# A change to a kernel

A Trainium2 kernel in raw Bass. Each change is traced through the code before it is run; then its result is given, and at the end why.

## The inputs

From the reference program:

~~~python
D_MODEL = 1024
BATCH = 1
SEQ = 512
DEPTH = 2
DEC_BATCH = 8
DEC_SEQ = 4
PAST_LEN = 1024
PAGE_SIZE = 128
N_A_LAYERS = DEPTH // 2
N_B_LAYERS = DEPTH - N_A_LAYERS
CHUNK = 128
A_WIDTH = 3 * D_MODEL // 4
A_GROUPS = 4
A_GROUP_DIM = A_WIDTH // A_GROUPS
MEM_TOKENS = 256
MEM_HEADS = 4
MEM_HEAD_DIM = 64
MEM_WIDTH = MEM_HEADS * MEM_HEAD_DIM
HEAD_DIM = 64
NSA_HEADS = A_WIDTH // HEAD_DIM
NSA_KV_HEADS = 4
GQA_GROUP = NSA_HEADS // NSA_KV_HEADS
NSA_WIDTH = NSA_HEADS * HEAD_DIM
KV_WIDTH = NSA_KV_HEADS * HEAD_DIM
N_BRANCH = 3
CMP_BLOCK = 32
CMP_STRIDE = 16
CMP_RATIO = CMP_BLOCK // CMP_STRIDE
CMP_HIDDEN = 2 * HEAD_DIM
SEL_BLOCK = 64
SEL_TOPK = 16
WINDOW = 512
SEL_Q_BLOCK = 32
ROPE_THETA = 500000.0
ROPE_DIM = HEAD_DIM // 4
D_FF = 4 * D_MODEL
DEEPNORM_ALPHA = (2.0 * DEPTH) ** 0.25
DEEPNORM_BETA = (8.0 * DEPTH) ** -0.25
LN_EPS = 1e-5
NEG = -1e30
FORCE_BONUS = 1e4
kernel_name = "yoco_gmlp_nsa_memory_decoder_step"
~~~

The reference program's inputs, by name, type and shape:

~~~text
x_prompt: float32 [1, 512, 1024]
x_sample: float32 [8, 4, 1024]
cache_cmp_kv: float32 [80, 128, 2, 4, 64]
cache_slc_kv: float32 [80, 128, 2, 4, 64]
cache_win_kv: float32 [8, 512, 2, 4, 64]
cache_mem_kv: float32 [2, 8, 256, 2, 4, 64]
page_table: int32 [8, 8]
mem_prompt: float32 [1, 256, 1024]
w_in_a: float32 [1, 1024, 1792]
ln_v_g: float32 [1, 768]
ln_v_b: float32 [1, 768]
w_spatial: float32 [1, 4, 128, 128]
b_spatial: float32 [1, 4, 128]
w_out_a: float32 [1, 1024, 1024]
w_in_b: float32 [1, 1024, 1060]
w_out_b: float32 [1, 1024, 1024]
w_kv_shared: float32 [1024, 1536]
cmp_pe: float32 [32, 2, 64]
w_phi1: float32 [32, 2, 64, 128]
w_phi2: float32 [2, 128, 64]
w_mem_kv: float32 [2, 1024, 512]
ln1_g: float32 [2, 1024]
ln1_b: float32 [2, 1024]
ln2_g: float32 [2, 1024]
ln2_b: float32 [2, 1024]
w_up: float32 [2, 1024, 4096]
w_down: float32 [2, 4096, 1024]
~~~

## The kernel

This version passes the check below. Parts that the changes do not touch are left out, as marked.

~~~python
from contextlib import ExitStack
import numpy as np
import concourse.bass as bass
from concourse import mybir
F32 = mybir.dt.float32
F32R = mybir.dt.float32r
I32 = mybir.dt.int32
ACT = mybir.ActivationFunctionType
ALU = mybir.AluOpType
AX = mybir.AxisListType.X
P = 128
D = 1024
KD = D // P
SEQ, NB, DEC = 512, 8, 4
SAMP = NB * DEC
TOK = SEQ + SAMP
HALF = TOK // 2
NQT = SEQ // P
NT = NQT + 1
AW = 768
KA = AW // P
HD = 64
NH, NG, GQ = 12, 4, 3
FF = 4096
# ... lines 25 to 40 left out
SLOT = 2048
# ... lines 42 to 74 left out
def weight_slots(w):
# ... lines 76 to 82 left out
    def down(m, half, tile):
        rows = m[half * FF // 2:(half + 1) * FF // 2, tile * P:(tile + 1) * P]
# ... lines 85 to 99 left out
IN_B = [(0, 256), (256, 256), (512, 256), (768, 146), (914, 146)]
W_MEM, W_INA, W_OUTA, W_MLP0, W_KV, W_INB, W_OUTB, W_MLP1 = 0, 4, 11, 15, 47, 53, 58, 62
N_SLOTS = 94
T_MEM, T_INA, T_OUTA, T_MLP0 = 0, 8, 22, 30
T_KV = T_MLP0 + 2 * (16 + 8)
T_INB = T_KV + 30
T_OUTB = T_INB + 25
T_MLP1 = T_OUTB + 8
def build(nc, w, o, scratch):
    with ExitStack() as ctx:
# ... lines 110 to 118 left out
        def sem(name):
            return ctx.enter_context(nc.semaphore(name))
        ps = ctx.enter_context(nc.psum_tensor("ps", [P, 8, 512], F32))
        cst = sb("cst", [P, NCONST])
        resid = sb("resid", [P, KD, TOK])
        XPAD = KD * TOK + 96
        x_hi = sb("x_hi", [P, XPAD], F32R)
        x_lo = sb("x_lo", [P, XPAD], F32R)
        w_raw = sb("w_raw", [P, 2, SLOT])
# ... lines 128 to 137 left out
        mean = sb("mean", [P, TOK])
# ... lines 139 to 168 left out
        q_mem = [sb(f"q_mem{i}", [P, NB * P], F32, at=addr[x] + 4 * KA * TOK) for i, x in enumerate(("x_hi", "x_lo"))]
# ... lines 170 to 176 left out
        def x3(t):
            return t[:, 0:KD * TOK].rearrange("p (k t) -> p k t", k=KD)
        ident = cst[:, C_ID:C_ID + P]
        ones = cst[:, C_ONE:C_ONE + P]
        def region(t, at, *shape, parts=P):
            n = int(np.prod(shape))
            v = t[0:parts, at:at + n]
            names = "abcd"[:len(shape)]
            if len(shape) == 1:
                return v
            return v.rearrange(f"p ({' '.join(names)}) -> p {' '.join(names)}",
                               **{x: s for x, s in zip(names[:-1], shape[:-1])})
# ... lines 189 to 192 left out
        split_ready = sem("split_ready")
        tile_done = sem("tile_done")
        read_act = sem("read_act")
# ... lines 196 to 219 left out
        def out_of(t):
            n = sum(x == dve_reads[t] for x in dve_reads[:t + 1])
            return (read_dve if dve_reads[t] else read_act), n
        def load_slot(sp, s, lots):
            for parts, ks, src in lots:
                n = src.shape[-1]
                dst = w_raw[parts, s % 2, 0:slot_k(s) * n].rearrange("p (k c) -> p k c", c=n)
# ... lines 227 to 253 left out
        def feature_tile(pe, par, bank, c0, nk, width, src_hi, src_lo, late=None):
# ... lines 255 to 281 left out
        def pe_token_slot(pe, s, t0, n_tok_tiles, a_hi, a_lo, width):
            pe.wait_ge(split_ready, s + 1)
            wv_hi = w_hi[:, s % 2, 0:KD * width].rearrange("p (k c) -> p k c", c=width)
            wv_lo = w_lo[:, s % 2, 0:KD * width].rearrange("p (k c) -> p k c", c=width)
            for j in range(n_tok_tiles):
                t = t0 + j
                if t >= 2:
                    pe.wait_ge(*out_of(t - 2))
                terms = []
                for k in range(KD):
                    terms += split_terms(a_hi(k, j), a_lo(k, j), wv_hi[:, k, :], wv_lo[:, k, :])
                product(ps[:, 2 * (t % 2), 0:width], terms, tile_done)
# ... lines 294 to 304 left out
        ln_lo = sem("ln_lo")
# ... lines 306 to 320 left out
        def pool_sums(pool, src, par, ready, ready_at, ln, step, cols=slice(0, TOK)):
            pool.wait_ge(ready, ready_at)
            pool.wait_ge(sum1_done, sums_at(ln) + step)
            nc.gpsimd.tensor_tensor(sum1[:, cols], sum1[:, cols], src, ALU.add).then_inc(sum1_done, 1)
            pool.wait_ge(sq_ready, sum(LN_STEPS[:ln]) + step + 1)
            pool.wait_ge(sum2_done, sums_at(ln) + step)
            nc.gpsimd.tensor_tensor(sum2[:, cols], sum2[:, cols], sq[:, par, cols], ALU.add).then_inc(sum2_done, 1)
# ... lines 328 to 367 left out
        def half_no(j, half):
            return 16 * j + KD * half
# ... lines 370 to 379 left out
        def half_tile(pe, par, bank, c0, nk, width, src_hi, src_lo, half, midway=None):
# ... lines 381 to 391 left out
        def pe_tail(pe, j):
            tiles, per = tail_tiles(j), TAIL[j] // 2
            last = [W_OUTA + 2, W_MLP0 + 30, W_OUTB + 2, W_MLP1 + 30][j]
            if per == 2:
                nk, width, src_hi, src_lo = KD, 256, xk(x_hi), xk(x_lo)
            else:
                nk, width, src_hi, src_lo = 16, P, lambda k: h_hi[:, k, :], lambda k: h_lo[:, k, :]
            for i, (t, m) in enumerate(tiles):
                if i % per == 0:
                    pe.wait_ge(split_ready, last + i // per + 1)
                if i < 2:
                    pe.wait_ge(*out_of(t - 2))
                half_tile(pe, (last + i // per) % 2, tail_bank(j, i, 0), P * (i % per), nk, width, src_hi, src_lo,
                          0).then_inc(tail_done, 1)
            for i, (t, m) in enumerate(tiles):
# ... lines 407 to 411 left out
                half_tile(pe, (last + i // per) % 2, tail_bank(j, i, 1), P * (i % per), nk, width, src_hi, src_lo, 1,
                          midway).then_inc(tile_done, 1)
# ... lines 414 to 423 left out
        def tail_add(dve, j, i, half):
            t, m = tail_tiles(j)[i]
            r, out = resid[:, m, cols_of(half)], ps[:, tail_bank(j, i, half), 0:HALF]
            if half:
                dve.wait_ge(tile_done, t + 1)
# ... lines 429 to 437 left out
        def act_norm(act, j, half, m):
            cols = cols_of(half)
            act.wait_ge(scaled, KA + half_no(j, half) + m + 1)
            nc.scalar.activation(x_tile(x_hi, m)[:, cols] if j < 3 else resid[:, m, cols], resid[:, m, cols], ACT.Identity,
                                 bias=lnp[:, 16 * j + 8 + m:16 * j + 9 + m]).then_inc(ln_hi, 1)
        def act_tail(act, j):
# ... lines 444 to 466 left out
            if j < 3:
                for m in range(KD):
                    act.wait_ge(ln_lo, half_no(j, 1) + m + 1)
                    r = resid[:, m, cols_of(1)]
                    nc.scalar.activation(r, r, ACT.Identity, bias=lnp[:, 16 * j + 8 + m:16 * j + 9 + m]).then_inc(ln_whole, 1)
        def pool_tail(pool, j):
# ... lines 473 to 475 left out
            for half in range(2):
                pool.wait_ge(mean_ready, stat_no(j, half))
                for m in range(KD):
                    r = resid[:, m, cols_of(half)]
                    nc.gpsimd.tensor_tensor(r, r, mean[:, cols_of(half)], ALU.subtract).then_inc(centred, 1)
# ... lines 481 to 483 left out
            if j < 3:
                for m in range(KD):
                    pool.wait_ge(ln_lo, half_no(j, 0) + m + 1)
                    r = resid[:, m, cols_of(0)]
                    nc.gpsimd.tensor_scalar(r, r, lnp[:, 16 * j + 8 + m:16 * j + 9 + m], None, ALU.add).then_inc(ln_whole, 1)
        def dve_norm(dve, j, half, between=None):
            cols = cols_of(half)
            for m in range(KD + 2):
                if m == 4 and between is not None:
                    between()
                if m < KD:
                    r = resid[:, m, cols]
                    dve.wait_ge(centred, KA + half_no(j, half) + m + 1)
                    nc.vector.scalar_tensor_tensor(out=r, in0=r, scalar=lnp[:, 16 * j + m:16 * j + m + 1],
                                                   in1=rstd[:, cols], op0=ALU.mult, op1=ALU.mult).then_inc(scaled, 1)
                if m >= 2 and j < 3:
                    n = m - 2
                    dve.wait_ge(ln_hi, half_no(j, half) + n + 1)
                    nc.vector.scalar_tensor_tensor(out=x_tile(x_lo, n)[:, cols], in0=resid[:, n, cols],
                                                   scalar=lnp[:, 16 * j + 8 + n:16 * j + 9 + n],
                                                   in1=x_tile(x_hi, n)[:, cols].bitcast(F32), op0=ALU.add,
                                                   op1=ALU.subtract).then_inc(ln_lo, 1)
# ... lines 506 to 527 left out
        MLP_W, MLP_T = (W_MLP0, W_MLP1), (T_MLP0, T_MLP1)
# ... lines 529 to 535 left out
        def pe_mlp(pe, l):
            for h in range(2):
                s0, t0 = MLP_W[l] + 16 * h, MLP_T[l] + 24 * h
                up_read, down_read = out_of(t0)[1], out_of(t0 + 16)[1]
                def up(i, first, last):
# ... lines 541 to 543 left out
                    for e in range(2):
                        pe.wait_ge(split_ready, s0 + e + 1 + 2 * i)
                        for n in range(2):
                            pe.wait_ge(read_act, up_read + 2 * e + n - 2 + 4 * i)
                            feature_tile(pe, (s0 + e) % 2, 2 * ((t0 + n) % 2), P * n, KD, 256, xk(x_hi), xk(x_lo))
                def down(i, first, last):
# ... lines 550 to 552 left out
                    for e in range(2):
                        pe.wait_ge(split_ready, s0 + 8 + e + 1 + 2 * i)
                        pe.wait_ge(read_dve, down_read + e - 2 + 2 * i)
                        if first and e == 1:
                            pe.wait_ge(*out_of(t0 + 15))
# ... lines 558 to 560 left out
                def first_slots():
                    def normed(half, midway=None):
                        par = s0 % 2
                        wv_hi, wv_lo = (x[:, par, :].rearrange("p (k c) -> p k c", c=256) for x in (w_hi, w_lo))
                        for k in range(KD):
                            if midway is not None and k == 4:
                                midway()
                            pe.wait_ge(ln_lo, half_no(2 * l, half) + k + 1)
                            for n in range(2):
# ... lines 570 to 575 left out
                                if half == 1 and k == KD - 1:
                                    mm.then_inc(tile_done, 1)
                    pe.wait_ge(split_ready, s0 + 1)
                    normed(0, lambda: pe_ln_half(pe, 2 * l, 1))
                    pe.wait_ge(split_ready, s0 + 2)
# ... lines 581 to 583 left out
                    for n in range(2):
                        half_tile(pe, (s0 + 1) % 2, 5 + 2 * ((t0 + n) % 2), P * n, KD, 256, xk(x_hi), xk(x_lo),
                                  1).then_inc(tile_done, 1)
                pe.wait_ge(*out_of(t0 - 1))
                each(pe, 4, up, False, h == 0)
                pe.wait_ge(*out_of(t0 + 14))
                pe.wait_ge(h_lo_ready, 32 * l + 16 * h + 13)
                each(pe, 4, down, h == 1, True)
        def act_mlp(act, l):
            for h in range(2):
                s0, t0, q0 = MLP_W[l] + 16 * h, MLP_T[l] + 24 * h, 32 * l + 16 * h
# ... lines 595 to 597 left out
                def up(i, first, last):
                    for e in range(2):
                        if not (first and e == 0):
                            split(i, e, 0, t0 + 2 * e + 4 * i)
                        for n in range(2):
                            t, q = t0 + 2 * e + n, q0 + 2 * e + n
                            act.wait_ge(tile_done, t + 1 + 4 * i)
                            act.wait_ge(sq_h_ready, max(q - 1, 0) + 4 * i)
                            bank = 2 * (t % 2) + (4 if first and e == 1 else 0)
                            nc.scalar.activation(halves(tmp[:, n, :]), ps[:, bank:bank + 2, 0:HALF],
                                                 ACT.Relu).then_inc(read_act, 1)
                            act.wait_ge(read_act, out_of(t)[1] + 4 * i)
                            nc.scalar.activation(h_hi[:, bass.ds(4 * i + 2 * e + n, 1), :], tmp[:, n:n + 1, :],
                                                 ACT.Square).then_inc(h_hi_ready, 1)
                def down(i, first, last):
                    for e in range(2):
                        if not (last and e == 1):
                            split(i, e, 8, t0 + 16 + e + 2 * i)
                        if last:
                            continue
                        if h == 1:
                            t = t0 + 16 + e
                            act_square(act, resid[:, bass.ds(2 * i + e, 1), :], e, read_dve, out_of(t)[1] + 2 * i,
# ... lines 621 to 623 left out
        def dve_mlp(dve, l):
            for h in range(2):
                s0, t0, q0 = MLP_W[l] + 16 * h, MLP_T[l] + 24 * h, 32 * l + 16 * h
# ... lines 627 to 637 left out
                def down(i, first, last):
                    for e in range(2):
# ... lines 640 to 643 left out
                        t = t0 + 16 + e
                        dve.wait_ge(tile_done, t + 1 + 2 * i)
                        r = resid[:, bass.ds(2 * i + e, 1), :].rearrange("p a (h t) -> p (a h) t", h=2)
                        if h == 0:
                            dve.wait_ge(ln_whole, 16 * (2 * l + 1))
                            nc.vector.scalar_tensor_tensor(out=r, in0=r, scalar=ALPHA, in1=pair(t), op0=ALU.mult,
                                                           op1=ALU.add).then_inc(read_dve, 1)
                        else:
                            nc.vector.tensor_tensor(r, r, pair(t), ALU.add).then_inc(read_dve, 1)
                each(dve, 4, up, False, h == 0)
                each(dve, 4, down, h == 1)
        def pool_mlp(pool, l):
            pool_clear_sums(pool, 2 * l + 2)
            for h in range(2):
                t0, q0 = MLP_T[l] + 24 * h, 32 * l + 16 * h
                def up(i, first, last):
                    for e in range(2):
                        for n in range(2):
                            t, q = t0 + 2 * e + n, q0 + 2 * e + n
                            pool.wait_ge(read_act, out_of(t)[1] + 4 * i)
# ... lines 664 to 666 left out
                def down(i, first, last):
                    if last:
                        return
                    for e in range(2):
                        pool_sums(pool, resid[:, bass.ds(2 * i + e, 1), :].rearrange("p a t -> p (a t)"), e,
                                  read_dve, out_of(t0 + 16 + e)[1] + 2 * i, 2 * l + 2, 2 * i + e)
                each(pool, 4, up, False)
                if h == 1:
                    each(pool, 4, down, True)
        def sp_mlp(sp, l):
            m_up, m_down = w["w_up"][l].rearrange("(k p) n -> p k n", p=P), w["w_down"][l]
            for h in range(2):
                s0 = MLP_W[l] + 16 * h
                def up(i, first, last):
                    for e in range(2):
                        s = s0 + e
                        sp.wait_ge(split_ready, s - 1 + 2 * i)
                        dst = w_raw[:, s % 2, :].rearrange("p (k c) -> p k c", c=256)
                        sp.dma_start(dst, m_up[:, :, bass.ds(h * FF // 2 + 256 * e + 512 * i, 256)]).then_inc(raw_in[s % 2], 16)
                def down(i, first, last):
                    for e in range(2):
                        s = s0 + 8 + e
                        sp.wait_ge(split_ready, s - 1 + 2 * i)
                        dst = w_raw[:, s % 2, :].rearrange("p (k c) -> p k c", c=P)
                        rows = m_down[h * FF // 2:(h + 1) * FF // 2, bass.ds(P * e + 2 * P * i, P)]
                        sp.dma_start(dst, rows.rearrange("(k p) n -> p k n", p=P)).then_inc(raw_in[s % 2], 16)
                each(sp, 4, up, False)
                each(sp, 4, down, False)
        def sp_slots(sp, s0, n):
# ... lines 696 to 702 stand in the diff
        more_consts_in = sem("more_consts_in")
        half_in = sem("half_in")
        phi1_in = sem("phi1_in")
        phi1_b_in = sem("phi1_b_in")
        cmp_in = [sem("cmp_in_even"), sem("cmp_in_odd")]
        rows_ready = sem("rows_ready")
        turned = sem("turned")
        turned_act = sem("turned_act")
        turned_dve = sem("turned_dve")
        params_turned = sem("params_turned")
        params_read = sem("params_read")
        hidden = sem("hidden")
        gelued = sem("gelued")
        blocks = sem("blocks")
        blocks_read = sem("blocks_read")
        phi_hi_ready = sem("phi_hi_ready")
        phi_ready = [sem("phi_ready_keys"), sem("phi_ready_values")]
        cmp_raw = [xalt, walt]
        gel = region(arena, 16384, 2, 512)
        pe_row = region(small_rows, 3 * P, P, parts=1)
        phi1_values_in = sem("phi1_values_in")
        pe_rows = region(small_rows, 0, P, parts=32)
        ln_rows = region(small_rows, P, P, parts=76)
        pe_cols = region(small_rows, 2 * P, 32)
        def phi_tiles(t):
            return t[:, :].rearrange("p (l c n) -> p l c n", c=2, n=P)
# ... lines 729 to 731 left out
        def load_phi1(eng, dst, done):
            for e in range(2):
                src = w["w_phi1"].rearrange("(l e) c d n -> e d l c n", e=2)[e]
                for c in range(2):
                    eng.dma_start(dst[HD * e:HD * e + HD, :, c, :], src[:, :, c, :]).then_inc(done, 16)
# ... lines 737 to 775 left out
        def pool_stage0(pool):
            pool.wait_ge(rows_ready, 1)
            for h, done in enumerate((half_in, cmp_in[0])):
# ... lines 779 to 793 left out
        def pe_turn_group(pe, raw, n, n_str, first_wait):
            c, s = n // 8 % 2, n % 8
            at = raw[0:n_str, 0:STRIDE * ROW].rearrange("p (s e x) -> p s e x", s=8, e=2)
# ... lines 797 to 868 left out
        def pe_compress_hidden(pe, q, src, wts, n0, n_seq, n_str):
            for c in range(2):
# ... lines 871 to 876 left out
                for s in range(8):
                    nc.tensor.matmul(out, wts[:, s, c, :], src[:, c, s, :], start=s == 0, stop=False,
                                     skip_group_check=True)
                for s in range(8):
                    nxt = src[:, c, s, :].rearrange("p (a n) -> p a n", n=n_str)[:, :, 1:n_str]
                    mm = nc.tensor.matmul(out1, wts[:, 8 + s, c, :], nxt, start=False, stop=s == 7,
                                          skip_group_check=True)
                mm.then_inc(hidden, 1)
        def act_compress_gelu(act, q, dst, cols, cs=(0, 1)):
# ... lines 886 to 947 left out
        def act_stage0(act):
            def phi(c):
                act.wait_ge(phi1_values_in if c else phi1_in, 32)
                nc.scalar.activation(phi_tiles(phi_hi)[:, :, c, :], phi_tiles(phi_raw)[:, :, c, :], ACT.Copy).then_inc(phi_hi_ready, 1)
# ... lines 952 to 967 left out
        def dve_stage0(dve):
            def phi(c):
                dve.wait_ge(phi_hi_ready, c + 1)
                lo, raw, hi = (phi_tiles(t)[:, :, c, :] for t in (phi_lo, phi_raw, phi_hi))
                nc.vector.tensor_tensor(lo, raw, hi.bitcast(F32), ALU.subtract).then_inc(phi_ready[c], 1)
# ... lines 973 to 986 left out
            nc.vector.tensor_scalar(rows_c[:, 1:4], pages_c[:, 1:4], float(PAGE // STRIDE), cst[:, C_K8:C_K8 + 1],
                                    ALU.mult, ALU.add).then_inc(rows_ready, 1)
# ... lines 989 to 1004 left out
            for q in range(1, 5):
                if q == 4:
                    dve.wait_ge(more_consts_in, 16)
                    dve.wait_ge(pages_in, 16 * (3 + NB))
                    nc.vector.tensor_scalar(rows_s[:, :], pages_s[:, :], float(PAGE // 8), cst[:, C_K16:C_K16 + 1],
                                            ALU.mult, ALU.add).then_inc(rows_ready, 1)
# ... lines 1011 to 1033 left out
        def pool_stage1(pool):
            pool.wait_ge(turned, 48)
            pool.dma_start(x_rows[:, 0:4, :], w["x_prompt"][0].rearrange("(j p) d -> p j d", p=P)).then_inc(rows_in, 16)
            pool.dma_start(x_rows[0:SAMP, 4, :], w["x_sample"].rearrange("b t d -> (b t) d")).then_inc(rows_in, 16)
# ... lines 1038 to 1060 left out
        def act_stage1(act):
            for n in range(10, 14):
                act.wait_ge(x_turned, n + 1)
                k = 4 * (n % 2)
                nc.scalar.activation(m_hi[:, k:k + 4, (n - 10) // 2 * P:((n - 10) // 2 + 1) * P],
                                     ps[:, 4 + n % 4, :].rearrange("p (k m) -> p k m", k=4), ACT.Copy).then_inc(mem_hi_ready, 1)
            for s in range(W_MEM, W_MEM + 4):
# ... lines 1068 to 1071 left out
                if s in (W_MEM + 1, W_MEM + 2):
                    k = s - W_MEM - 1
                    nc.scalar.activation(x3(x_hi)[:, 4 * k:4 * k + 4, :], resid[:, 4 * k:4 * k + 4, :],
                                         ACT.Copy).then_inc(x_hi_ready, 1)
                for j in range(2):
                    t = 2 * s + j
                    act.wait_ge(tile_done, t + 1)
                    nc.scalar.activation(mkv[:, s // 2, j, 256 * (s % 2):256 * (s % 2) + 256],
                                         ps[:, 2 * (t % 2), 0:256], ACT.Copy).then_inc(read_act, 1)
            meet(act, 1)
        def dve_stage1(dve):
# ... lines 1083 to 1098 left out
            nc.vector.memset(x_lo[:, KD * TOK:XPAD].bitcast(F32), 0.0).then_inc(operands_ready, 1)
# ... lines 1100 to 1128 left out
        def pe_att(pe, att, sm, before=no_prep):
            duos = att["duos"]
            for k in range(len(duos) + VALUE_LAG):
# ... lines 1132 to 1153 left out
                if 0 <= v < len(duos) and duos[v]["block"] is None:
# ... lines 1155 to 1164 left out
                    for c in range(chunks):
                        for e in range(2):
                            mm = nc.tensor.matmul(ps[HD * e:HD * e + HD, u["out"] % 2, cols], u["v"](c, e), pt_place(att, u, e)[:, c, :],
                                                  start=u["opens"] and c == 0, stop=u["last"] and c == chunks - 1,
                                                  skip_group_check=True)
                    mm.then_inc(sm["summed"], 1)
        def att_copy(eng, e, att, sm, v):
# ... lines 1172 to 1175 left out
            dst = att["ptc"][u["block"]][:, e, :, :] if u["block"] is not None else \
# ... lines 1177 to 1331 left out
        def act_mem_key(act, M, sm, b):
# ... lines 1333 to 1335 left out
            nc.scalar.activation(M["kt"][:, b % 2, :, :], ps[:, M["key_bank"] + b % 2, :].rearrange("p (t m) -> p t m", t=2),
                                 ACT.Copy).then_inc(sm["kt_ready"], 1)
# ... lines 1338 to 1341 left out
        def act_mem_sums(act, M, sm):
            act.wait_ge(sm["summed"], M["past"]["summed"] + 1)
            nc.scalar.activation(M["sums"][:, 0:8 * P].rearrange("p (b c) -> p b c", b=2), ps[0:8, 0:2, :],
                                 ACT.Copy).then_inc(sm["exp_done"], 1)
        def dve_mem_queries(dve, M, sm):
            dve.wait_ge(sm["q_ready"], M["past"]["q_ready"] + 1)
            for h in range(NG):
                e, tt = h % 2, h // 2
                dst = strided(M["q"][tt][HD * e:HD * e + HD, 0, 4 * h:4 * h + 1], (P + 16, NB), (1, DEC))
# ... lines 1351 to 1431 left out
        def pool_stage2(pool):
# ... lines 1433 to 1438 left out
            pool.wait_ge(*out_of(7))
# ... lines 1440 to 1450 left out
            for m in range(KA):
                nc.gpsimd.tensor_tensor(v_t[:, m, :], v_t[:, m, :], mean[:, :], ALU.subtract).then_inc(centred, 1)
# ... lines 1453 to 1458 left out
        def pe_stage2(pe):
# ... lines 1460 to 1472 left out
            pe.wait_ge(*out_of(T_OUTA - 1))
# ... lines 1474 to 1516 left out
        def act_stage2(act):
            for s in range(W_INA, W_INA + 7):
                act_split(act, s + 1)
                for n in range(2):
                    t = T_INA + 2 * (s - W_INA) + n
                    x = t - T_INA
                    act.wait_ge(tile_done, t + 1)
                    dst = (u_t[:, x, :] if x < KA else v_t[:, x - KA, :] if x < 2 * KA else qm_a[:, x - 2 * KA, :])
                    nc.scalar.activation(halves(dst), pair(t), ACT.Gelu_apprx_tanh if x < 2 * KA else ACT.Copy).then_inc(read_act, 1)
# ... lines 1526 to 1537 left out
            for n in range(KA):
                act.wait_ge(gated, n + 1)
                nc.scalar.activation(x_tile(x_hi, n), u_t[:, n, :], ACT.Copy).then_inc(gated_hi, 1)
# ... lines 1541 to 1544 left out
        def dve_stage2(dve):
# ... lines 1546 to 1557 left out
            dve.wait_ge(*out_of(T_OUTA - 1))
# ... lines 1559 to 1569 left out
            for n in range(10):
# ... lines 1571 to 1573 left out
                width = 512 if part == 0 else AW - 512
                nc.vector.tensor_copy(v_rows[0:m, j, 512 * part:512 * part + width],
                                      ps[0:m, 4 + n % 4, 0:width]).then_inc(vt_read, 1)
# ... lines 1577 to 1607 left out
        def sp_stage2(sp):
            sp.wait_ge(tile_done, tiles_through(W_OUTA - 1))
# ... lines 1610 to 1612 left out
            sp.dma_start(o["gmlp_v"][0].rearrange("b t c -> (b t) c"), v_rows[0:SAMP, 4, :]).then_inc(v_out, 16)
# ... lines 1614 to 1616 left out
        def act_out(act, l):
            s0, t0 = (W_OUTA, T_OUTA) if l == 0 else (W_OUTB, T_OUTB)
# ... lines 1619 to 1625 left out
        def dve_out(dve, l):
            s0, t0 = (W_OUTA, T_OUTA) if l == 0 else (W_OUTB, T_OUTB)
            for s in range(s0, s0 + 2):
                dve_split(dve, s + 1)
                for n in range(2):
                    m = 2 * (s - s0) + n
                    dve.wait_ge(tile_done, t0 + m + 1)
                    if l:
                        dve.wait_ge(ln_whole, 16 * 2)
                    nc.vector.scalar_tensor_tensor(out=halves(resid[:, m, :]), in0=halves(resid[:, m, :]), scalar=ALPHA,
                                                   in1=pair(t0 + m), op0=ALU.mult, op1=ALU.add).then_inc(read_dve, 1)
            dve_split(dve, s0 + 3)
            dve_tail(dve, 2 * l)
        def pool_out(pool, l):
            t0 = T_OUTA if l == 0 else T_OUTB
# ... lines 1641 to 1652 left out
        q_rows = region(arena, 0, 5, AW)
        k_rows = region(arena, 3840, 2, 5, 256)
        v_bank = region(arena, 6400, 5, 2, 256)
        gm = region(arena, 8960, 5, 292)
# ... lines 1657 to 1660 left out
        def q_place(head):
            g, r = divmod(head, GQ)
            return (g // 2 * GQ + r) * 2 + g % 2
        Q_RUNS = [[(0, 3), (3, 1)], [(4, 2), (6, 2)], [(8, 1), (9, 3)]]
        def x_tok(t):
            return lambda k, j: t[:, k * TOK + j * P:k * TOK + (j + 1) * P]
        def rope(dve, v, pitch, heads):
# ... lines 1668 to 1677 left out
            nc.vector.tensor_tensor(b, t[2], t[3], ALU.add).then_inc(roped, 1)
# ... lines 1679 to 1681 left out
        def turn_list():
            def key_groups(br, buf):
                gr = [[(k_rows[:, buf, j, pr * P:(pr + 1) * P], P, j * P) for j in range(NQT)] for pr in range(2)]
                return gr + [[(k_rows[0:SAMP, buf, NQT, pr * P:(pr + 1) * P], SAMP, pr * SAMP) for pr in range(2)]]
            q = [[(q_rows[:, j, x * P:(x + 1) * P], P, j * P) for j in range(NQT)] for x in range(KA)]
            q += [[(q_rows[0:SAMP, NQT, x * P:(x + 1) * P], SAMP, x * SAMP) for x in range(KA)]]
            m = [[(gm[:, j, 36 + tt * P:36 + (tt + 1) * P], P, j * P) for j in range(NQT)] for tt in range(2)]
            m += [[(gm[0:SAMP, NQT, 36 + tt * P:36 + (tt + 1) * P], SAMP, tt * SAMP) for tt in range(2)]]
# ... lines 1690 to 1693 left out
        def pe_turn(pe, x):
            for i, group in enumerate(TURNS[x]):
# ... lines 1696 to 1701 left out
        def act_turned(act, x, dsts):
            for i, (dst, cols) in enumerate(dsts):
# ... lines 1704 to 1706 left out
                if len(dst.shape) == 3:
                    src = src.rearrange("p (a t) -> p a t", t=SAMP)
                nc.scalar.activation(dst, src, ACT.Copy).then_inc(heads_read, 1)
        def key_dsts(br):
            return [(k_t[:, br - 1, pr, 0:SEQ], SEQ) for pr in range(2)] + [(k_t[:, br - 1, :, SEQ:TOK], 2 * SAMP)]
# ... lines 1712 to 1714 left out
        def pe_kv_first(pe):
            def place(p):
                return ps[:, kv_bank(p), 0:256]
            def terms_of(c, j, k):
                wv_hi, wv_lo = (x[:, (W_KV + c) % 2, :].rearrange("p (k c) -> p k c", c=256) for x in (w_hi, w_lo))
                return split_terms(x_tok(x_hi)(k, j), x_tok(x_lo)(k, j), wv_hi[:, k, :], wv_lo[:, k, :])
            def normed(p0, half, midway=None):
                for k in range(KD):
                    if midway is not None and k == 4:
                        midway()
                    pe.wait_ge(ln_lo, half_no(1, half) + k + 1)
                    for p in (p0, p0 + 1):
                        for x, (lhsT, rhs) in enumerate(terms_of(*KV_FIRST[p], k)):
                            mm = nc.tensor.matmul(place(p), lhsT, rhs, start=k == 0 and x == 0, stop=k == KD - 1 and x == 2)
                        if k == KD - 1:
                            mm.then_inc(tile_done, 1)
            def plain(p):
                if p >= 4:
                    pe.wait_ge(*out_of(T_KV + p - 4))
                product(place(p), [y for k in range(KD) for y in terms_of(*KV_FIRST[p], k)], tile_done)
            pe.wait_ge(*out_of(T_KV - 1))
            pe.wait_ge(split_ready, W_KV + 1)
            normed(0, 0, lambda: pe_ln_half(pe, 1, 1))
            pe.wait_ge(split_ready, W_KV + 2)
            plain(2)
            plain(3)
            pe.wait_ge(*out_of(T_KV + 1))
# ... lines 1742 to 1756 stand in the diff
            pe.wait_ge(roped, 4)
            pe_turn(pe, 2)
            pe_turn(pe, 3)
            meet(pe, 3)
        def act_kv(act, p):
# ... lines 1762 to 1767 stand in the diff
                    act_split(act, W_KV + 2)
                act_kv(act, p)
            for c in range(2, 6):
# ... lines 1771 to 1788 stand in the diff
                            to, at = q_place(first), 64 * (first - 4 * c)
                            ins = nc.scalar.activation(strided(q_rows[:, j, to * HD:to * HD + 1], (2 * HD, n), (1, HD)),
                                                       ps[:, 2 * (t % 2), at:at + n * HD].rearrange("p (h d) -> p h d", d=HD),
                                                       ACT.Copy)
                    else:
                        ins = nc.scalar.activation(gm[:, j, 146 * (c - 3):146 * (c - 2)], ps[:, 2 * (t % 2), 0:146], ACT.Copy)
                    ins.then_inc(read_act, 1)
                if c == 0:
                    act_turned(act, 1, key_dsts(2))
                if c == 3:
                    act.wait_ge(*out_of(T_INB + 19))
                    nc.scalar.activation(gm[:, :, 0:36], gm[:, :, 0:36], ACT.Sigmoid).then_inc(gates_ready, 1)
            act_turned(act, 2, [(q_t[:, x, 0:SEQ], SEQ) for x in range(KA)] + [(q_t[:, :, SEQ:TOK], KA * SAMP)])
# ... lines 1802 to 1807 stand in the diff
                if c % 2 == 0:
                    dve.wait_ge(*out_of(T_KV + (5 * c + 4 if c else 6)))
                    rope(dve, k_rows[:, {0: 0, 2: 0, 4: 1}[c], :, :], 256, NG)
            for c in range(4):
                dve_split(dve, W_INB + c + 1)
                if c == 2:
                    dve.wait_ge(*out_of(T_INB + 14))
                    rope(dve, q_rows, AW, NH)
            dve.wait_ge(heads_read, turn_base(2) + KA + 1)
            dve.wait_ge(q_bd_clear, 1)
            for g in range(NG):
                e, pr = g % 2, g // 2
                src = strided(q_t[HD * e:HD * e + HD, pr * GQ, SEQ:SEQ + 1], (DEC, NB), (TOK, GQ), (1, DEC))
                dst = strided(q_bd[HD * e:HD * e + HD, pr, 0, 12 * g:12 * g + 1], (QROWS, NB), (DEC, GQ), (1, DEC))
                nc.vector.tensor_copy(dst, src)
            meet(dve, 3)
        def pool_stage3(pool):
            nc.gpsimd.memset(q_bd[:, :, :, :], 0.0).then_inc(q_bd_clear, 1)
            names = ("cmp", "slc", "win")
            for c in range(6):
                br, kv = c // 2, c % 2
                if kv == 0:
                    pool.wait_ge(roped, br + 1)
                else:
                    pool.wait_ge(*out_of(T_KV + 5 * c + 4))
                src = v_bank[:, :, br - 1, :] if c in (3, 5) else k_rows[:, {0: 0, 1: 1, 2: 0, 4: 1}[c], :, :]
                done = kv_out[c] if c < 2 else outputs
                pool.dma_start(o[names[br] + "_p"].rearrange("(j p) v x -> v p j x", p=P)[kv], src[:, 0:4, :]).then_inc(done, 16)
                if br < 2:
                    dst = o[names[br] + "_s"][:, kv, :]
                    pool.dma_start(dst, src[0:SAMP, NQT, :]).then_inc(done, 16)
                else:
                    for b in range(NB):
                        pool.dma_start(o["win_s"][b, 512 - DEC:512, kv, :], src[DEC * b:DEC * b + DEC, NQT, :]).then_inc(outputs, 16)
            pool.wait_ge(sums_used, sums_used_by(3))
            for b in range(2):
                pool_mem_key(pool, 1, MB, mem_b, b)
            pool.wait_ge(gates_ready, 1)
            pool.dma_start(scratch, gm[0:SAMP, NQT, 0:36]).then_inc(gates_out, 16)
            pool.wait_ge(gates_out, 16)
            for b in range(NB):
                src = bass.AP(scratch.tensor, scratch.offset + DEC * 36 * b, [[3, NH], [36, DEC], [1, 3]])
                pool.dma_start(gs[:, b, :], src).then_inc(gates_in, 16)
            pool.wait_ge(roped, 4)
            for b in range(2, 4):
                pool_mem_key(pool, 1, MB, mem_b, b)
            meet(pool, 3)
        OUT_STAGE3 = 16 * (2 * 2 + 2 * (1 + NB))
# ... lines 1856 to 1879 left out
        s_turned, s_read_a, s_read_d, s_scored, s_max, s_exp, s_normed, s_summed, s_moved, s_sum_turned, s_out = (
            sem(f"s_{x}") for x in ("turned", "read_act", "read_dve", "scored", "max", "exp", "normed",
                                    "summed", "moved", "sum_turned", "out"))
        slc_places = [w_raw[:, :, :].rearrange("p a c -> p (a c)"), xalt[:, 0:4096], xalt[:, 4096:8192]]
# ... lines 1884 to 1889 left out
        p_new = region(walt, 4608, 2, SAMP, parts=QROWS)
# ... lines 1891 to 1894 left out
        pt_n = region(walt, 5248, 2, QROWS, parts=SAMP)
# ... lines 1896 to 1911 left out
        def nsa_att(duos, outs):
            def block_duo(p):
                def scores(bank):
                    for e in range(2):
                        yield (ps[:, bank + e, 0:384].rearrange("p (r i n) -> p r i n", i=NQT, n=32), ident_r,
                               strided(cmp_r[:, 0:1], (0, GQ), (32, NQT), (1, 32)), True, False)
                    for i in range(NQT):
                        for r in range(GQ):
                            at, q = 32 * (NQT * r + i), slice(i * P, (i + 1) * P)
                            for x, (a, b) in enumerate(((q_hi[p][:, r, q], kc_hi[:, p, :]), (q_hi[p][:, r, q], kc_lo[:, p, :]),
# ... lines 1922 to 1949 left out
            def block_values(p, i):
                def values(bank):
                    rows = slice(32 * i, 32 * i + 32)
# ... lines 1953 to 1960 left out
            for p in range(2):
                for i in TILES:
# ... lines 1963 to 1967 left out
                    rows, cols = slice(GQ * p, GQ * p + GQ), slice(i * P, (i + 1) * P)
# ... lines 1969 to 1987 left out
        def act_prep(act, k):
            if k == 0:
                nc.scalar.activation(kc_hi, kc_p[:, :, :], ACT.Copy)
                nc.scalar.activation(ident_r, ident, ACT.Copy)
                nc.scalar.activation(cmp_r, cst[:, C_CMP:C_CMP + P], ACT.Copy).then_inc(prep_hi, 1)
            if k in (5, 6):
                for e in range(2):
                    h = k - 5
                    nc.scalar.activation(halves_r[HD * e:HD * e + HD, h, :, :],
                                         strided(cst[HD * h:HD * h + HD, C_ID:C_ID + 1], (C_CAUS + 384 - C_ID, 2), (1, P)),
                                         ACT.Copy).then_inc(halves_ready, 1)
            for p, x in prep_steps(k):
                hi, raw, _, scale = prep_part(p, x)
                nc.scalar.activation(hi, raw, ACT.Copy, scale=scale).then_inc(prep_hi, 1)
        def dve_prep(dve, k):
# ... lines 2003 to 2005 left out
            for p, x in prep_steps(k):
                hi, raw, lo, scale = prep_part(p, x)
# ... lines 2008 to 2011 left out
        def v_parts(place, rows, n):
            raw, split = (x.rearrange("p (s x) -> p s x", s=n) for x in (place, rows[:, :]))
# ... lines 2014 to 2049 left out
        def pe_stage4(pe):
# ... lines 2051 to 2145 left out
            def values(b):
# ... lines 2147 to 2152 left out
                for c, parts in enumerate(chunks):
                    for x, v in enumerate(parts):
                        nc.tensor.matmul(ps[0:112, 7, at:at + 256], pt_s[:, c, :], v, start=c == 0 and x == 0, stop=False,
                                         skip_group_check=True)
# ... lines 2157 to 2225 left out
        def act_stage4(act):
# ... lines 2227 to 2237 left out
            def move_sums(b):
# ... lines 2239 to 2241 left out
                nc.scalar.activation(sums_s[:, b % 2, :], ps[0:112, 7, 256 * (b % 2):256 * (b % 2) + 256],
                                     ACT.Copy).then_inc(s_moved, 1)
# ... lines 2244 to 2277 left out
        def dve_stage4(dve):
# ... lines 2279 to 2380 left out
            for g in range(NG):
                e, pr = g % 2, g // 2
                src = strided(ps[HD * e:HD * e + HD, 3, 24 * pr + 12 * e:24 * pr + 12 * e + 1], (QROWS, NB), (DEC, GQ), (1, DEC))
                dst = strided(o_s[HD * e:HD * e + HD, pr * GQ, 0:1], (DEC, NB), (SAMP, GQ), (1, DEC))
# ... lines 2385 to 2523 left out
~~~

## The check

Each version is built for the chip and then run in the instruction-level simulator with its race detector on. The run must end, and the outputs must be finite and agree with the reference within bounds. A version can fail by a data race, a semaphore race, a deadlock, NaN or inf, wrong values, a read of memory that it has not written, or a refusal by the build. The simulator fills memory that was never written with NaN and refuses most reads of bytes that still belong to an earlier tile.

## Change 1, to the kernel above

~~~diff
--- before.py
+++ after.py
@@ -696,7 +696,10 @@
             for s in range(s0, s0 + n):
                 if s >= 2:
                     sp.wait_ge(split_ready, s - 1)
+                if W_KV + 4 <= s < W_INB + 7:
+                    sp.wait_ge(tile_done, T_KV + 5 * (s - 2 - W_KV) + 1)
                 load_slot(sp, s, slots[s])
+        x_whole = sem("x_whole")
         small_in = sem("small_in")
         pages_in = sem("pages_in")
         first_page_in = sem("first_page_in")
@@ -1742,15 +1745,31 @@
             normed(4, 1)
             for p in range(6, 10):
                 plain(p)
+        x_samples = region(mean, 0, KD, SAMP)
+        def quarters(width):
+            return [(g, c, min(c + -(-width // 4), width)) for g, c in enumerate(range(0, width, -(-width // 4)))]
+        def pe_samples_slot(pe, s, t, width):
+            pe.wait_ge(*out_of(t - 2))
+            raw = w_raw[:, s % 2, 0:KD * width].rearrange("p (k c) -> p k c", c=width)
+            for k in range(KD):
+                for g, c0, c1 in quarters(width):
+                    mm = nc.tensor.matmul(ps[SAMP * g:SAMP * g + SAMP, 2 * (t % 2), 0:c1 - c0], x_samples[:, k, :], raw[:, k, c0:c1],
+                                          start=k == 0, stop=k == KD - 1, skip_group_check=True)
+            mm.then_inc(tile_done, 1)
+        def pe_rows_slot(pe, s, t0, width):
+            pe.wait_ge(split_ready, s + 1)
+            pe_samples_slot(pe, s, t0, width)
+            pe_token_slot(pe, s, t0 + 1, NQT, x_tok(x_hi), x_tok(x_lo), width)
         def pe_stage3(pe):
             pe_kv_first(pe)
+            pe.wait_ge(x_whole, 1)
             for c in range(2, 6):
-                pe_token_slot(pe, W_KV + c, T_KV + 5 * c, 5, x_tok(x_hi), x_tok(x_lo), 256)
+                pe_rows_slot(pe, W_KV + c, T_KV + 5 * c, 256)
                 if c == 3:
                     pe.wait_ge(roped, 2)
                     pe_turn(pe, 0)
             for c in range(5):
-                pe_token_slot(pe, W_INB + c, T_INB + 5 * c, 5, x_tok(x_hi), x_tok(x_lo), IN_B[c][1])
+                pe_rows_slot(pe, W_INB + c, T_INB + 5 * c, IN_B[c][1])
                 if c == 0:
                     pe.wait_ge(roped, 3)
                     pe_turn(pe, 1)
@@ -1762,6 +1781,11 @@
             c, j = KV_FIRST[p]
             act.wait_ge(tile_done, T_KV + p + 1)
             nc.scalar.activation(k_rows[:, c, j, :], ps[:, kv_bank(p), 0:256], ACT.Copy).then_inc(read_act, 1)
+        def act_samples_slot(act, t, width, place):
+            act.wait_ge(tile_done, t + 1)
+            for g, c0, c1 in quarters(width):
+                ins = nc.scalar.activation(place(c0, c1), ps[SAMP * g:SAMP * g + SAMP, 2 * (t % 2), 0:c1 - c0], ACT.Copy)
+            ins.then_inc(read_act, 1)
         def act_stage3(act):
             for p in range(2, 10):
                 if p == 7:
@@ -1771,18 +1795,24 @@
                 act_split(act, W_KV + c + 1)
                 if c in (2, 4):
                     act.wait_ge(kv_out[0 if c == 2 else 1], 32)
-                for j in range(5):
-                    t = T_KV + 5 * c + j
+                rows = v_bank[:, :, c // 2 - 1, :] if c in (3, 5) else k_rows[:, {0: 0, 1: 1, 2: 0, 4: 1}[c], :, :]
+                act_samples_slot(act, T_KV + 5 * c, 256, lambda c0, c1: rows[0:SAMP, NQT, c0:c1])
+                for j in range(NQT):
+                    t = T_KV + 5 * c + 1 + j
                     act.wait_ge(tile_done, t + 1)
-                    dst = v_bank[:, j, c // 2 - 1, :] if c in (3, 5) else k_rows[:, {0: 0, 1: 1, 2: 0, 4: 1}[c], j, :]
-                    nc.scalar.activation(dst, ps[:, 2 * (t % 2), 0:256], ACT.Copy).then_inc(read_act, 1)
+                    nc.scalar.activation(rows[:, j, :], ps[:, 2 * (t % 2), 0:256], ACT.Copy).then_inc(read_act, 1)
                 if c == 3:
                     act_turned(act, 0, key_dsts(1))
             for c in range(5):
                 if c < 4:
                     act_split(act, W_INB + c + 1)
-                for j in range(5):
-                    t = T_INB + 5 * c + j
+                if c < 3:
+                    act_samples_slot(act, T_INB + 5 * c, 256, lambda c0, c1: q_rows[0:SAMP, NQT, q_place(4 * c + c0 // HD) * HD:
+                                                                                    (q_place(4 * c + c0 // HD) + 1) * HD])
+                else:
+                    act_samples_slot(act, T_INB + 5 * c, 146, lambda c0, c1: gm[0:SAMP, NQT, 146 * (c - 3) + c0:146 * (c - 3) + c1])
+                for j in range(NQT):
+                    t = T_INB + 5 * c + 1 + j
                     act.wait_ge(tile_done, t + 1)
                     if c < 3:
                         for first, n in Q_RUNS[c]:
@@ -1802,6 +1832,9 @@
             act_turned(act, 3, [(qm_b[:, x, 0:SEQ], SEQ) for x in range(2)] + [(qm_b[:, :, SEQ:TOK], 2 * SAMP)])
             meet(act, 3)
         def dve_stage3(dve):
+            dve.wait_ge(ln_lo, half_no(1, 1) + KD)
+            nc.vector.tensor_tensor(x_samples, x3(x_hi)[:, :, SEQ:TOK].bitcast(F32), x3(x_lo)[:, :, SEQ:TOK].bitcast(F32),
+                                    ALU.add).then_inc(x_whole, 1)
             for c in range(6):
                 if c:
                     dve_split(dve, W_KV + c + 1)
~~~

### Trace

**1. Hunks in order.**
- `sp_slots`: slots with `W_KV + 4 <= s < W_INB + 7` also wait on `tile_done` before `load_slot`. New semaphore `x_whole`.
- PE: `x_samples` is a view of `mean`. `quarters`, `pe_samples_slot` and `pe_rows_slot` are new. The sample tile comes first in each slot, into quadrants 0 to 3 of bank `2 * (t % 2)`, and four prompt tiles follow.
- ACT: `act_samples_slot` copies four quadrants into partitions 0:32 of row block `NQT` in `k_rows`, `v_bank`, `q_rows` or `gm`. The prompt loops shrink to `NQT`.
- DVE: writes `x_samples` = hi + lo and increments `x_whole`.

**2. Is `w_raw` held while PE reads it?** Formerly only the splitters read its weight slots. Now `raw = w_raw[:, s % 2, ...]` is a PE read, and `split_ready >= s - 1` no longer covers it. For s = W_KV+4 = 51 the new wait is T_KV + 5·2 + 1 = 89, the completion of tile T_KV+10 = 88, which is the sample tile of slot 49 in the same half. In the middle, s = W_INB+2 = 55 waits 78 + 5·6 + 1 = 109, tile T_INB = 108, the sample tile of slot 53. At the end, s = W_INB+6 = 59 waits 78 + 50 + 1 = 129, tile 128 = T_INB+20, the sample tile of slot 57. Slots 49 to 57 are exactly those PE reads raw. The count rises on the last matmul of that tile, and TensorE matmuls complete in program order. The bytes are protected. On the fill side, `pe.wait_ge(split_ready, s + 1)` precedes the read, and a split needs the landed load.

**3. Does the new SP wait make a cycle?** Before c = 3, ACT runs `act_split(W_KV + 4)`, needing load 51 and so tile 88 done. ACT read tile 88 in the c = 2 trip, so it is done. In general the split before slot c needs the sample tile of slot c-1, already read by ACT. DVE's split of the same slot waits on the same load. Its rope for c = 2 comes after `dve_split(W_KV + 3)` and needs tiles 88 to 92, none of which needs a load later than that split. PE's sample tile in slot c waits `out_of(t - 2)`, a tile of slot c-1 that ACT reads before asking for a later split. Nothing circles back.

**4. `x_samples`: ready, and free of other users?** DVE waits `ln_lo` at half_no(1,1) + 8 = 24 + 8 = 32, the last normalisation write of j = 1. Each `ln_lo` follows `ln_hi`, so ACT's x_hi is included; x_lo is DVE's own write, covered by the semaphore. Pool's subtraction reads `mean` and raises `centred`, on which `scaled` and then `ln_hi` depend, so those reads are over. DVE performed those increments before this stage, so it does not wait on itself. PE waits `x_whole` before the first use. The view takes 8·32 = 256 of 544 columns. Whether the temporaries of `rope` touch `mean` is in left-out lines.

**5. Is the matmul legal and right?** lhsT is [128, 32], rhs [128, 64] or at most 37 columns, both fp32 by their declarations. Output starts at 0, 32, 64 and 96; the Trainium skill's tensor engine page lists these four as column tile starts, and different column tiles may share a bank. Does one quarter's `start` wipe another's sum, since k is the outer loop? The PSUM page makes the cleared region bank × quadrant, and each quarter has its own quadrant. All four start at k = 0 and then accumulate. hi + lo reassembles x, and raw equals the split weights' sum, so the product agrees with the old one.

**6. Tile numbers and banks.** Slot c has sample t = T_KV+5c, then T_KV+5c+1 to T_KV+5c+4: five as before. Each has one `tile_done` and one `read_act`, the latter on the fourth copy only; ScalarE is strict FIFO. PE waits `out_of(t - 2)` in both routines, so tile 90 waits for 88's copies before reusing bank 0. For tile 88 the wait is on tile 86, as before the change; `kv_bank` is left out. Waits such as `out_of(T_INB + 14)` still mean the whole slot.

**7. Destinations.** `quarters(256)` gives 0, 64, 128, 192; for `q_rows`, head 4c+g goes to `q_place(4c+g)·64`, one head per quarter. c = 2, g = 3 gives head 11, in range. `quarters(146)` steps 37: 0–37, 37–74, 74–111, 111–146, covering all. `act.wait_ge(kv_out...)` still precedes the write into `k_rows`. The lambdas are called at once, so the loop variables are current. The copy from quadrant 3 to partitions 0:32 changes start partition; ScalarE operands each have their own start.

**8. Does any reader still touch partitions 32 to 127 of block 4?** Formerly all 128 partitions were written, by reading past the token edge. Now `rope(dve, q_rows, AW, NH)` has the whole `q_rows`, and `gm[:, :, 0:36]` Sigmoid reads all partitions of block 4, of which 32 to 127 get no write in this stage. `k_rows` is safe: `act_kv` writes `k_rows[:, c, j, :]` for both buffers, j = 4 presumably included in `KV_FIRST`.

For `q_rows` and `gm` the question is what lay there. They sit in `arena` at 0–3840 and 8960–10420. `gel` ends at 16384 + 1024 = 17408, exactly 2·16·544, the size of `h_hi` plus `h_lo`. That points to the MLP's hidden values lying over the arena on all 128 partitions, though the declarations are left out. If so, the stale data is finite and stays in its partitions, since rope and Sigmoid work lane by lane.

**9. Are those stale accesses ordered, and do they reach a result?** ACT's Sigmoid after DVE's `h_lo` write: PE waited `h_lo_ready` before the down products, and ACT waited for later `tile_done`. DVE's rope after ACT's `h_hi` and PE's reads: it waits `read_act`, behind `tile_done`. Consumers take `q_rows[0:SAMP, NQT, ...]`, `gm[0:SAMP, NQT, ...]` and `src[0:SAMP, NQT, :]`; none takes rows 32 upward.

**10. Weighing.** No certain fault appears. The riskiest new access is PE's read of `w_raw`, closed by `sp.wait_ge(tile_done, T_KV + 5 * (s - 2 - W_KV) + 1)`. The remaining doubts are the narrower write of block 4 under full-partition readers, which would give an unwritten read if the arena was not filled earlier, and hidden users of `mean`. The forecast is a pass.

Verdict before the run: it passes the check (chance of passing: 79 in 100).

### Result

The version read memory that it had not written, or went out of bounds.

~~~text
RuntimeError: Attempt to read data for sbuf tensor arena_56 (id: 13) accessed memory that's potentially conflicting with
  - h_hi_57 (line 117, 
~~~

## Trying a fix

Step 8 names the accesses but wrongly accepts stale data. The message refuses a read through `arena_56` of bytes still held by `h_hi_57`; it is cut after "line 117,". `act_samples_slot` now writes block 4 only on partitions 0:32, where the old copies wrote all 128. `rope(dve, q_rows, AW, NH)` then reads columns within 3072 to 3840 on every partition, so rows 32 up likely still belong to `h_hi`. The Sigmoid on `gm[:, :, 0:36]` has the same slip, and `v_bank` lost the same rows. `k_rows` was likely filled by `act_kv`. A repair can write these rows through the arena, after the MLP's last read and before those readers. Ahead of the `x_samples` add, its increment of `x_whole` orders the writes.

~~~diff
--- before.py
+++ after.py
@@ -1834,4 +1834,6 @@
         def dve_stage3(dve):
             dve.wait_ge(ln_lo, half_no(1, 1) + KD)
+            for rows in (q_rows[:, NQT, :], v_bank[:, NQT, :, :], gm[:, NQT, :]):
+                nc.vector.memset(rows, 0.0)
             nc.vector.tensor_tensor(x_samples, x3(x_hi)[:, :, SEQ:TOK].bitcast(F32), x3(x_lo)[:, :, SEQ:TOK].bitcast(F32),
                                     ALU.add).then_inc(x_whole, 1)
~~~

DVE has already waited in `tail_add` for the MLP's last tiles, so the zeros follow PE's reads of the hidden values. PE waits `x_whole`, ACT waits `tile_done`, and `rope` waits `read_act`, so copies and readers follow the zeros. No count changes. The risk is a left-out temporary in these columns, a detector that wants an increment on each memset, or a hidden user of `mean`. A pass is likelier than not. Chance of passing: 77 in 100.

The patched version passed the check.

The run confirms that zeroing block 4 through the arena satisfies the check; it was not run on a chip. This cures the refused read. The three memsets were tested only together, so the run proves neither the Sigmoid's part nor a need for the `v_bank` one, whose rows from 32 up in block 4 have no printed reader; the `gm` one also clears more than columns 0:36. The body of `rope` and the placement of `h_hi` and `h_lo` are left out, so the printed code does not show which of the two readers was refused. By the printed consumers the zeroed rows reach no output, so the patch gives the readers bytes that belong to the arena and mends no wrong value. All three precede the `x_samples` add, so PE's `x_whole` wait now covers them too.

## Why change 1 failed

The deciding rule is the stated check's own: most reads of bytes that still belong to an earlier tile are refused, whether or not the value is finite or used. Before the change, `for j in range(5)` copied block 4 on every partition, and that protected both readers. On a chip (not run) the printed code shows no wrong result: each lane's stale value stays in its partition, and the printed consumers take `0:SAMP`.

The trace in hindsight. Step 8 asked the right question and found both readers, and it even placed the MLP's hidden values over the arena. It then closed on "the stale data is finite and stays in its partitions", which answers whether results change. The check as stated asks who owns the bytes, and under that rule a read of the overlaid bytes without a new write through the arena is the failure.

Step 9 added ordering and the consumers' `0:SAMP`, neither of which gives the bytes a new owner. Step 10 was too narrow: it feared the read only "if the arena was not filled earlier", while such a read of bytes filled through another tensor is refused as well.

The closure of `k_rows` in step 8 agrees with the patched version, which leaves those rows alone and passes.

To carry over. When a change narrows a write to part of a block in a reused buffer, list every reader that still spans the full block; under this check most reads of a byte that still belongs to an earlier tensor fail even if it is finite and never reaches a result.
